# A change to a kernel

A Trainium2 kernel in Tile. Each change is traced through the code before it is run; then its result is given, and at the end why.

## The inputs

From the reference program:

~~~python
D_MODEL = 1024
BATCH = 1
SEQ = 512
DEPTH = 2
HEAD_DIM = 64
BLOCK = 128
A_GROUPS = ((128, 1), (512, 4), (2048, 16))
A_HEADS = 8
A_TOTAL_HEADS = len(A_GROUPS) * A_HEADS
B_Q_HEADS = 8
B_KV_HEADS = 2
B_WINDOW = 128
C_HEADS = 8
C_Q_RANK = 256
C_KV_RANK = 128
C_NOPE = 64
C_ROPE = 32
C_V = 64
ROPE_BASE = 10000.0
REL_BUCKETS = 32
REL_MAX_DIST = 2048
N_REL_HEADS = A_TOTAL_HEADS + B_Q_HEADS
N_BRANCH = 3
BRANCH_WIDTH = 512
D_FF = 2816
CONV_WIDTH = 3
ALPHA = (2 * DEPTH) ** 0.25
BETA = (8 * DEPTH) ** -0.25
LN_EPS = 1e-5
RMS_EPS = 1e-6
NEG = -1e30
A_QKV_COLS = len(A_GROUPS) * 3 * A_HEADS * HEAD_DIM
B_Q_COLS = B_Q_HEADS * HEAD_DIM
B_KV_COLS = 2 * B_KV_HEADS * HEAD_DIM
C_DQ_COLS = C_Q_RANK
C_DKV_COLS = C_KV_RANK + C_ROPE
GATE_COLS = N_BRANCH * D_MODEL
D_IN = IN_SPLITS[-1] + GATE_COLS
kernel_name = "hybrid_dilated_swa_mla_convglu_block"
_drawn_inputs = setup_inputs
def setup_inputs(seed: int = 0) -> dict:
    key = jax.random.key(seed)
    ks = jax.random.split(key, 20)
    f32 = jnp.float32
    nrm = lambda k, shape, scale: jax.random.normal(k, shape, f32) * scale
    return {
        'x': jax.random.normal(ks[0], (BATCH, SEQ, D_MODEL), f32),
        'rel_table': nrm(ks[1], (REL_BUCKETS, N_REL_HEADS), 0.2),
        'w_in': nrm(ks[2], (DEPTH, D_MODEL, D_IN), D_MODEL ** -0.5),
        'b_gate': nrm(ks[3], (DEPTH, GATE_COLS), 0.01),
        'sinks': nrm(ks[4], (DEPTH, B_Q_HEADS), 0.5),
        'q_norm_g': 1.0 + nrm(ks[5], (DEPTH, C_Q_RANK), 0.05),
        'kv_norm_g': 1.0 + nrm(ks[6], (DEPTH, C_KV_RANK), 0.05),
        'w_uq': nrm(ks[7], (DEPTH, C_Q_RANK, C_HEADS * (C_NOPE + C_ROPE)), C_Q_RANK ** -0.5),
        'w_ukv': nrm(ks[8], (DEPTH, C_KV_RANK, C_HEADS * (C_NOPE + C_V)), C_KV_RANK ** -0.5),
        'w_branch': nrm(ks[9], (DEPTH, N_BRANCH, BRANCH_WIDTH, D_MODEL), BRANCH_WIDTH ** -0.5 * BETA),
        'w_out': nrm(ks[10], (DEPTH, D_MODEL, D_MODEL), D_MODEL ** -0.5 * BETA),
        'ln1_g': 1.0 + nrm(ks[11], (DEPTH, D_MODEL), 0.05),
        'ln1_b': nrm(ks[12], (DEPTH, D_MODEL), 0.01),
        'w_ffn_up': nrm(ks[13], (DEPTH, D_MODEL, 2 * D_FF), D_MODEL ** -0.5),
        'conv_w': nrm(ks[14], (DEPTH, CONV_WIDTH, 2 * D_FF), CONV_WIDTH ** -0.5),
        'conv_b': nrm(ks[15], (DEPTH, 2 * D_FF), 0.01),
        'w_ffn_down': nrm(ks[16], (DEPTH, D_FF, D_MODEL), D_FF ** -0.5 * BETA),
        'ln2_g': 1.0 + nrm(ks[17], (DEPTH, D_MODEL), 0.05),
        'ln2_b': nrm(ks[18], (DEPTH, D_MODEL), 0.01),
    }
def setup_inputs(seed=0):
    import zlib
    import numpy as np
    out = dict(_drawn_inputs(seed))
    spreads = {}
    factors = {'rel_table': 8.0,
     'b_gate': 8.0,
     'sinks': 8.0,
     'q_norm_g': 8.0,
     'kv_norm_g': 8.0,
     'w_uq': 2.96,
     'ln1_b': 3.887,
     'conv_b': 8.0,
     'ln2_b': 4.029}
    for name, (base, spread) in spreads.items():
        noise = np.random.default_rng([zlib.crc32(name.encode()), seed]).standard_normal(out[name].shape)
        drawn = base * np.exp(spread * noise) if base else spread * noise
        out[name] = __import__('jax').numpy.asarray(drawn.astype(out[name].dtype))
    for name, factor in factors.items():
        out[name] = (out[name] * factor).astype(out[name].dtype)
    return out
~~~

## The kernel

This version passes the check below.

~~~python
import math
from collections import deque
from contextlib import ExitStack
import numpy as np
import concourse.bass as bass
import concourse.tile as tile
from concourse import mybir
from concourse._compat import with_exitstack
from concourse.masks import make_identity
F32 = mybir.dt.float32
F32R = mybir.dt.float32r
AF = mybir.ActivationFunctionType
ALU = mybir.AluOpType
AX = mybir.AxisListType
DVE = mybir.EngineType.DVE
P = 128
D = 1024
S = 512
KT = D // P
NT = S // P
DEPTH = 2
D_FF = 2816
ALPHA = (2 * DEPTH) ** 0.25
LN_EPS = 1e-5
RMS_EPS = 1e-6
NEG = -1e30
C_SCALE = 96.0 ** -0.5
UNIT = 24 * 0.218
SPAN = 3.5 * UNIT
COL_B = 4608
COL_BKV = COL_B + 512
COL_CQ = COL_BKV + 256
COL_CKV = COL_CQ + 256
COL_G = COL_CKV + 160
TABS = (384, 256, 256, 384)
def dap(base, offset, dims):
    return bass.AP(tensor=base.tensor, offset=base.offset + offset, ap=[list(d) for d in dims])
class Weights:
    AHEAD_LOAD, AHEAD_SPLIT = 4, 2
    def __init__(self, nc, raw_pool, pool, specs):
        self.nc, self.raw_pool, self.pool, self.specs = nc, raw_pool, pool, specs
        self.raw, self.parts = {}, {}
        self.loaded = self.split_to = self.used = 0
    def load(self, upto):
        while self.loaded < min(upto, len(self.specs)):
            raw = self.raw_pool.tile([P, 1024], F32, name="wraw", tag="raw")
            for dst, src in self.specs[self.loaded][2]:
                self.nc.sync.dma_start(dst(raw), src)
            self.raw[self.loaded] = raw
            self.loaded += 1
    def split(self, upto):
        nc = self.nc
        while self.split_to < min(upto, len(self.specs)):
            i = self.split_to
            self.load(i + 1)
            _, n, _, pool = self.specs[i]
            raw = self.raw.pop(i)
            tag = "w" if pool is None else "s"
            hi, lo = ((pool or self.pool).tile([P, 1024], F32R, name=nm, tag=tag) for nm in ("whi", "wlo"))
            nc.scalar.activation(hi[:, :n], raw[:, :n], AF.Copy)
            nc.vector.tensor_tensor(lo[:, :n], raw[:, :n], hi[:, :n].bitcast(F32), ALU.subtract)
            self.parts[i] = (hi, lo)
            self.split_to += 1
    def next(self, key, kts, n):
        i = self.used
        assert self.specs[i][0] == key and self.specs[i][1] == kts * n, (self.specs[i], key)
        self.used += 1
        self.split(i + 1)
        self.load(i + 1 + self.AHEAD_LOAD)
        self.split(i + 1 + self.AHEAD_SPLIT)
        return tuple(a[:, :kts * n].rearrange("p (k n) -> p k n", k=kts) for a in self.parts.pop(i))
class Attention:
    def __init__(self):
        self.queue, self.scored, self.turned = deque(), deque(), deque()
        self.budget = 0.0
        self.span, self.end = SPAN, None
    def step(self):
        more = bool(self.queue)
        if self.turned:
            self.turned.popleft().values()
        if len(self.scored) > (1 if more else 0):
            item = self.scored.popleft()
            item.turn()
            self.turned.append(item)
        if more:
            item = self.queue.popleft()
            item.scores()
            self.scored.append(item)
    def items(self):
        return (*self.queue, *self.scored, *self.turned)
    def left(self):
        return sum(i.cost for i in self.queue) + 0.5 * (len(self.scored) + len(self.turned))
    def gap(self, time):
        if self.end is not None:
            self.end -= time
            self.span = max(self.end, UNIT)
        self.budget = min(self.budget + time * self.left() / self.span, 4.0)
        while self.items() and self.budget > 0.0:
            self.budget -= self.queue[0].cost if self.queue else 0.5
            self.step()
    def drain(self, test=lambda item: True):
        while any(test(i) for i in self.items()):
            self.step()
@with_exitstack
def hybrid_trunk(ctx: ExitStack, tc: tile.TileContext, I, out):
    nc = tc.nc
    cp = ctx.enter_context(tc.tile_pool(name="cp", bufs=1))
    xp = ctx.enter_context(tc.tile_pool(name="xp", bufs=1))
    rawp = ctx.enter_context(tc.tile_pool(name="rawp", bufs=4))
    wp = ctx.enter_context(tc.tile_pool(name="wp", bufs=6))
    sp = ctx.enter_context(tc.tile_pool(name="sp", bufs=22))
    tp = ctx.enter_context(tc.tile_pool(name="tp", bufs=2))
    dp = ctx.enter_context(tc.tile_pool(name="dp", bufs=1, space=bass.MemoryType.DRAM))
    ps = ctx.enter_context(tc.tile_pool(name="ps", bufs=1, space=bass.MemoryType.PSUM))
    def bank(tag, bufs, name):
        return ps.tile([P, 512], F32, name=name, tag=tag, bufs=bufs)
    def mm_bank(name):
        return bank("mm", 3, name)
    def pt_bank(name):
        return bank("pt", 2, name)
    def s_bank(name):
        return bank("sc", 2, name)
    def o_bank(name):
        return bank("o", 1, name)
    def four_banks(name, c):
        if c:
            return [mm_bank(name) if t < 3 else o_bank(name) for t in range(NT)]
        return [s_bank(name) if t < 2 else pt_bank(name) for t in range(NT)]
    def slot(name, dtype=F32):
        return sp.tile([P, 1024], dtype, name=name, tag="s")
    def mm3(o, lh, ll, rh, rl, start, stop):
        nc.tensor.matmul(o, lh, rh, start=start, stop=False)
        nc.tensor.matmul(o, lh, rl, start=False, stop=False)
        nc.tensor.matmul(o, ll, rh, start=False, stop=stop)
    def split_to(hi, lo, src, scale=None):
        if scale is None:
            nc.scalar.activation(hi, src, AF.Copy)
            nc.vector.tensor_tensor(lo, src, hi.bitcast(F32), ALU.subtract)
        else:
            nc.scalar.activation(hi, src, AF.Copy, scale=scale)
            nc.vector.scalar_tensor_tensor(lo, src, scale, hi.bitcast(F32), op0=ALU.mult, op1=ALU.subtract)
    specs = []
    def col_chunk(key, w, row0, ncols_w, c0, n, k0=0, kts=KT, pool=None):
        src = dap(w, row0 * ncols_w + k0 * P * ncols_w + c0, [[ncols_w, P], [P * ncols_w, kts], [1, n]])
        specs.append((key, kts * n, [(lambda r: r[:, :kts * n].rearrange("p (k n) -> p k n", k=kts), src)], pool))
    D_IN = I["w_in"].shape[-1]
    N_UP = 2 * D_FF
    KF = D_FF // P
    HALVES = ((0, 11), (11, 22))
    MIXERS = (0, 1, 2)
    GATES = [(i, f) for i in MIXERS for f in range(KT)]
    GATE_LEAD = 2
    A_JOBS = [(0, 0), (0, 1), (0, 2), (1, 1), (1, 2), (1, 0)]
    def plan(l):
        w_in, r_in = I["w_in"], l * D
        def win(key, c0, n, k0=0, kts=KT, pool=None):
            col_chunk((l, key), w_in, r_in, D_IN, c0, n, k0=k0, kts=kts, pool=pool)
        for k in range(0, KT, 2):
            win(("lat", k), COL_CQ, 416, k, 2, sp if k < 6 else None)
        for j, (hf, g) in enumerate(A_JOBS):
            c0 = g * 1536 + hf * 256
            for k in (0, 4):
                win((j, "v", k), c0 + 1024, 256, k, 4)
            for c in range(2):
                for nm, o in (("q", 0), ("k", 512)):
                    win((j, nm, c), c0 + o + c * P, P)
        win("bk", COL_BKV, P)
        win("bv", COL_BKV + P, P)
        for i in range(4):
            pieces = []
            for kv in range(2):
                src = dap(w_in, r_in * D_IN + COL_B + kv * 256 + i * 64, [[D_IN, P], [P * D_IN, KT], [1, 64]])
                pieces.append((lambda r, o=kv * 64: r.rearrange("p (k n) -> p k n", k=KT)[:, :, o:o + 64], src))
            specs.append(((l, "bq", i), 1024, pieces, None))
        for n in range(len(GATES) + GATE_LEAD):
            if n < len(GATES):
                i, f = GATES[n]
                win(("g", i, f), COL_G + i * D + f * P, P)
            if n >= GATE_LEAD:
                i, f = GATES[n - GATE_LEAD]
                if f % 2 == 0:
                    if i != 1:
                        col_chunk((l, "br", i, f), I["w_branch"], (l * 3 + i) * 512, D, f * P, 256, kts=4)
                        continue
                    pieces = []
                    for h in range(2):
                        src = dap(I["w_branch"], ((l * 3 + i) * 512 + h * 256) * D + f * P,
                                  [[D, 64], [64 * D, 4], [1, 256]])
                        pieces.append((lambda r, o=h * 64: r[o:o + 64].rearrange("p (k n) -> p k n", k=4), src))
                    specs.append(((l, "br", i, f), 1024, pieces, None))
        for c in range(2):
            for k in range(0, KT, 2):
                col_chunk((l, "wo", c, k), I["w_out"], l * D, D, c * 512, 512, k0=k, kts=2, pool=sp if c else None)
        for h0, h1 in HALVES:
            for f in range(h0, h1):
                col_chunk((l, "ug", f), I["w_ffn_up"], l * D, N_UP, f * P, P)
                col_chunk((l, "uv", f), I["w_ffn_up"], l * D, N_UP, D_FF + f * P, P)
            for c in range(2):
                for k in range(h0, h1, 2):
                    col_chunk((l, "dn", c, k), I["w_ffn_down"], l * D_FF, D, c * 512, 512, k0=k,
                              kts=min(2, h1 - k), pool=sp if (h1, c) == (KF, 1) and k >= h1 - 3 else None)
    for l in range(DEPTH):
        plan(l)
    W = Weights(nc, rawp, wp, specs)
    ident = cp.tile([P, P], F32, name="ident")
    make_identity(nc, ident)
    mhalf = cp.tile([P, 2], F32, name="mhalf")
    nc.gpsimd.memset(mhalf, -0.5)
    xin = {}
    for t in range(NT):
        xin[t] = slot(f"xin{t}")
        nc.sync.dma_start(xin[t], I["x"][0, t * P:(t + 1) * P, :])
        if t == 0:
            W.load(4)
    rope_c = cp.tile([P, NT, 32], F32, name="rope_c")
    rope_s = cp.tile([P, NT, 32], F32, name="rope_s")
    nc.sync.dma_start(rope_c, I["rope_c"].rearrange("(t p) f -> p t f", p=P))
    nc.sync.dma_start(rope_s, I["rope_s"].rearrange("(t p) f -> p t f", p=P))
    cmask = cp.tile([P, 512], F32, name="cmask")
    nc.sync.dma_start(cmask, I["cmask"])
    tabs = []
    rel = cp.tile([33, 32], F32, name="rel")
    nc.vector.memset(rel, NEG)
    nc.sync.dma_start(rel[:32], I["rel_table"])
    hots = [slot("hot"), slot("hot")]
    nc.sync.dma_start(hots[0][:33, :896], I["onehot0"])
    nc.sync.dma_start(hots[1][:33, :384], I["onehot1"])
    def make_tables():
        for g, L in enumerate(TABS):
            c0 = sum(TABS[:g % 3])
            p = s_bank("pt_tab")
            nc.tensor.matmul(p[:8, :L], rel[:, g * 8:(g + 1) * 8], hots[g // 3][:33, c0:c0 + L], start=True, stop=True)
            ts_ = tp.tile([8, 384], F32, name="tab", tag="w2", bufs=4)
            nc.vector.tensor_copy(ts_[:, :L], p[:8, :L])
            td = dp.tile([8, L], F32, name=f"tabd{g}")
            nc.sync.dma_start(td, ts_[:, :L])
            rep = dp.tile([P, 8 * L], F32, name=f"rep{g}")
            nc.sync.dma_start(rep, dap(td, 0, [[0, P], [1, 8 * L]]))
            tabs.append(rep)
    def load_bias(g, starts):
        L = TABS[g]
        n = 256 if g in (0, 3) else P
        per = 4 // len(starts)
        b = slot("bias")
        v = b[:, :4 * n].rearrange("p (h k) -> p h k", h=4)
        for a, h0 in enumerate(starts):
            nc.sync.dma_start(v[:, a * per:(a + 1) * per],
                                dap(tabs[g], h0 * L + 127, [[8 * L - 1, P], [L, per], [1, n]]))
        return v
    def new_xT():
        return (xp.tile([P, KT, S], F32R, name="xh", tag="xh"), xp.tile([P, KT, S], F32R, name="xl", tag="xl"))
    def put_xT(xT, t, x_tok):
        late = []
        for half in range(2):
            p = pt_bank("xtp")
            for k in range(4):
                nc.tensor.transpose(p[:, k * P:(k + 1) * P], x_tok[:, (half * 4 + k) * P:(half * 4 + k + 1) * P], ident)
            pv = p.rearrange("p (k n) -> p k n", k=4)
            hi, lo = (a[:, half * 4:half * 4 + 4, t * P:(t + 1) * P] for a in xT)
            nc.scalar.activation(hi, pv, AF.Copy)
            late.append((lo, pv, hi))
        def finish():
            for lo, pv, hi in late:
                nc.vector.tensor_tensor(lo, pv, hi.bitcast(F32), ALU.subtract)
        return finish
    xT = new_xT()
    put_xT(xT, 0, xin.pop(0))()
    def o1(o, w, c0, xT, gap, cols=slice(0, S)):
        wh, wl = w
        for k in range(KT):
            mm3(o, wh[:, k, c0:c0 + P], wl[:, k, c0:c0 + P], xT[0][:, k, cols], xT[1][:, k, cols],
                k == 0, k == KT - 1)
            if k == KT // 2 - 1:
                gap(UNIT / 2)
    def rsqrt(r, v, eps):
        nc.gpsimd.tensor_scalar(r, v, eps, None, op0=ALU.add)
        nc.gpsimd.tensor_tensor(r, r, mhalf[:, :r.shape[-1]], ALU.pow)
    def ln_stats(y, st, c):
        nc.vector.bn_stats(st[:, c, :], y[:, c * 512:(c + 1) * 512])
    def ln(y, st, g_bc, b_bc):
        mv = tp.tile([P, 4], F32, name="mv", tag="mv", bufs=4)
        nc.vector.bn_aggr(mv[:, 0:2], st)
        rsqrt(mv[:, 3:4], mv[:, 1:2], LN_EPS)
        nc.vector.scalar_tensor_tensor(y, y, mv[:, 0:1], g_bc, op0=ALU.subtract, op1=ALU.mult)
        nc.vector.scalar_tensor_tensor(y, y, mv[:, 3:4], b_bc, op0=ALU.mult, op1=ALU.add)
    def new_stats(n):
        return [tp.tile([P, 2, 6], F32, name="st", tag="st", bufs=4) for _ in range(n)]
    def bcast(src, off, n, t):
        nc.sync.dma_start(t, dap(src, off, [[0, P], [1, n]]))
    x_dram = None
    for l in range(DEPTH):
        att = Attention()
        gap = att.gap
        vecs = cp.tile([P, 5, 44], F32, name="vecs", tag="vecs", bufs=2)
        bg2 = cp.tile([P, 24], F32, name="bg2", tag="bg2", bufs=2)
        vr = slot("vr")[:44, :640].rearrange("p (a b) -> p a b", a=5)
        nc.gpsimd.memset(vr, 0.0)
        nc.sync.dma_start(vr[:, 0:3, :], I["conv_w"][l].rearrange("w (t f) -> t w f", f=P))
        nc.sync.dma_start(vr[:, 3, :], I["conv_b"][l].rearrange("(t f) -> t f", f=P))
        nc.sync.dma_start(vr[:24, 4, :], I["b_gate"][l].rearrange("(t f) -> t f", f=P))
        def make_vectors():
            p = pt_bank("vecp")
            for i in range(5):
                nc.tensor.transpose(p[:, i * 44:(i + 1) * 44], vr[:, i, :], ident[:44, :44])
            nc.scalar.activation(vecs, p[:, :220].rearrange("p (a b) -> p a b", a=5), AF.Copy)
            nc.scalar.mul(bg2, vecs[:, 4, :24], 0.5)
        qg = cp.tile([P, 384], F32, name="qg", tag="qg")
        bcast(I["q_norm_g"], l * 256, 256, qg[:, :256])
        bcast(I["kv_norm_g"], l * 128, 128, qg[:, 256:])
        sink = cp.tile([P, 2, 8], F32, name="sink", tag="sink")
        bcast(I["sinks"], l * 8, 8, sink[:, 0])
        nc.vector.tensor_scalar(sink[:, 1], sink[:, 0], -1.0, None, op0=ALU.mult)
        wl = [W.next((l, ("lat", k)), 2, 416) for k in range(0, KT, 2)]
        latT = [sp.tile([P, 2, S], F32R, name="latT", tag="s") for _ in range(3)]
        kr = cp.tile([P, NT, 32], F32, name="kr", tag="kr")
        def rope(dst, src, t, heads):
            c = rope_c[:, t, None, :].to_broadcast([P, heads, 32])
            s_ = rope_s[:, t, None, :].to_broadcast([P, heads, 32])
            r = tp.tile([P, 2, 2, 32], F32, name="rp", tag="rp")[:, :, :heads, :]
            nc.vector.tensor_tensor(r[:, 0], src, c, ALU.mult)
            nc.vector.tensor_tensor(r[:, 1, :, :16], src[:, :, 16:], s_[:, :, :16], ALU.mult)
            nc.vector.tensor_tensor(r[:, 1, :, 16:], src[:, :, :16], s_[:, :, 16:], ALU.mult)
            nc.vector.tensor_tensor(dst, r[:, 0], r[:, 1], ALU.add)
        for t in range(NT):
            if t + 1 in xin:
                put_xT(xT, t + 1, xin.pop(t + 1))()
            p = mm_bank("latp")
            for k in range(KT):
                mm3(p[:, :416], xT[0][:, k, t * P:(t + 1) * P], xT[1][:, k, t * P:(t + 1) * P],
                    wl[k // 2][0][:, k % 2, :], wl[k // 2][1][:, k % 2, :], k == 0, k == KT - 1)
            sq = tp.tile([P, 384], F32, name="sq", tag="w2", bufs=4)
            rs = tp.tile([P, 6], F32, name="rs", tag="rs")
            nc.scalar.activation(sq[:, :256], p[:, :256], AF.Square, scale=1.0 / 16.0, accum_out=rs[:, 0:1])
            nc.scalar.activation(sq[:, 256:], p[:, 256:384], AF.Square, scale=128.0 ** -0.5, accum_out=rs[:, 1:2])
            rsqrt(rs[:, 4:6], rs[:, 0:2], RMS_EPS)
            nc.vector.scalar_tensor_tensor(sq[:, :256], p[:, :256], rs[:, 4:5], qg[:, :256], op0=ALU.mult, op1=ALU.mult)
            nc.vector.scalar_tensor_tensor(sq[:, 256:], p[:, 256:384], rs[:, 5:6], qg[:, 256:], op0=ALU.mult, op1=ALU.mult)
            rope(kr[:, t, None, :], p[:, None, 384:416], t, 1)
            q = s_bank("latq")
            for i in range(3):
                nc.tensor.transpose(q[:, i * P:(i + 1) * P], sq[:, i * P:(i + 1) * P], ident)
            for i in range(3):
                split_to(latT[i][:, 0, t * P:(t + 1) * P], latT[i][:, 1, t * P:(t + 1) * P], q[:, i * P:(i + 1) * P])
        o_dram = [dp.tile([S, 512], F32, name=f"o_dram{i}", tag=f"o_dram{i}") for i in range(3)]
        def load_oT(i):
            res = [(slot("oth", F32R).rearrange("p (k n) -> p k n", k=2),
                    slot("otl", F32R).rearrange("p (k n) -> p k n", k=2)) for _ in range(2)]
            for a in range(2):
                od = slot("od").rearrange("p (k n) -> p k n", k=2)
                if i:
                    nc.sync.dma_start(od, dap(o_dram[i], a * 2 * P * S, [[S, P], [P * S, 2], [1, S]]))
                    split_to(*res[a], od)
                    continue
                nc.sync.dma_start(od, dap(o_dram[i], a * 2 * P * 512, [[512, P], [P * 512, 2], [1, 512]]))
                for t in range(2):
                    p = pt_bank("otp")
                    for k in range(4):
                        nc.tensor.transpose(p[:, k * P:(k + 1) * P], od[:, t, k * P:(k + 1) * P], ident)
                    ts_ = slice((2 * a + t) * P, (2 * a + t + 1) * P)
                    for h in range(2):
                        split_to(res[h][0][:, :, ts_], res[h][1][:, :, ts_],
                                 p[:, h * 256:(h + 1) * 256].rearrange("p (k n) -> p k n", k=2))
            return res
        class Item:
            def __init__(self, job, t):
                self.job, self.t = job, t
                self.cost, self.mixer = job.cost(t), job.mixer
            def scores(self):
                j, t = self.job, self.t
                nk = len(j.keys(t))
                n = nk * P
                self.sb = tp.tile([P, 512], F32, name="sb", tag="sb", bufs=4) if nk <= 2 else slot("sb")
                self.st = j.stats(t, self)
                v = self.sb[:, :2 * n].rearrange("p (h k) -> p h k", h=2)
                k0 = j.keys(t)[0] * P
                if j.joint:
                    p = s_bank("scp")
                    pp = [p[:, h * n:(h + 1) * n] for h in range(2)]
                    mm3(p[:, :2 * n], *j.qk_joint(slice(t * P, (t + 1) * P), slice(k0, k0 + n)), True, True)
                else:
                    pp = [s_bank("scp")[:, :n] for _ in range(2)]
                    ops = [j.qk(h, slice(t * P, (t + 1) * P), slice(k0, k0 + n)) for h in range(2)]
                    for a, b, first, last in ((0, 2, True, False), (0, 3, False, False), (1, 2, False, True)):
                        for p, o in zip(pp, ops):
                            nc.tensor.matmul(p, o[a], o[b], start=first, stop=last)
                for h in range(2):
                    nc.vector.tensor_tensor_reduce(v[:, h, :], pp[h], j.bias(h, nk), -j.scale, j.floor(h),
                                                   ALU.add, ALU.min, self.st[:, h:h + 1])
                for h in range(2):
                    nc.scalar.activation(v[:, h, :], v[:, h, :], AF.Exp, bias=self.st[:, h:h + 1], scale=-1.0,
                                         accum_out=self.st[:, 2 + h:3 + h])
            def turn(self):
                nt = 2 * len(self.job.keys(self.t))
                self.job.normalize(self, nt // 2 * P)
                self.p = []
                for a0 in range(0, nt, 4):
                    m = min(4, nt - a0)
                    p = pt_bank("ptp")
                    for a in range(a0, a0 + m):
                        nc.tensor.transpose(p[:, (a - a0) * P:(a - a0 + 1) * P], self.sb[:, a * P:(a + 1) * P], ident)
                    q = slot("pT", F32R).rearrange("p (a n) -> p a n", a=2)
                    split_to(q[:, 0, :m * P], q[:, 1, :m * P], p[:, :m * P])
                    self.p.append(q)
            def values(self):
                j, t = self.job, self.t
                keys = j.keys(t)
                nk = len(keys)
                o = o_bank("op")
                for h in range(2):
                    for a, kt in enumerate(keys):
                        q, c = self.p[(h * nk + a) // 4], (h * nk + a) % 4 * P
                        (ph, pl), v = (q[:, i, c:c + P] for i in range(2)), j.vv[kt // j.vt][:, kt % j.vt, j.vh + h]
                        if j.direct:
                            mm3(o[:64, h * P:(h + 1) * P], v[:, 0], v[:, 1], ph, pl, a == 0, a == nk - 1)
                        else:
                            v = v.rearrange("p a d -> p (a d)")
                            nc.tensor.matmul(o[:, h * P:(h + 1) * P], ph, v, start=a == 0, stop=False)
                            nc.tensor.matmul(o[:, h * P:(h + 1) * P], pl, v, start=False, stop=a == nk - 1)
                if j.direct:
                    ot = tp.tile([P, 2, P], F32, name="ot", tag="ot", bufs=3)[:64]
                    nc.scalar.activation(ot, o[:64, :2 * P].rearrange("p (h n) -> p h n", h=2), AF.Copy)
                    nc.gpsimd.dma_start(dap(o_dram[j.mixer], j.c * P * S + t * P, [[S, 64], [64 * S, 2], [1, P]]), ot)
                else:
                    j.finish(t, self, o)
        def halves(h, q, k, qs, ks):
            b = slice(h * 64, h * 64 + 64)
            return q[b, 0, qs], q[b, 1, qs], k[b, 0, ks], k[b, 1, ks]
        def block_diagonal(src):
            parts = []
            for nm in ("kh", "kl"):
                a = slot(nm, F32R).rearrange("p (h n) -> p h n", h=2)
                nc.gpsimd.memset(a[64:, 0, :].bitcast(F32), 0.0)
                nc.gpsimd.memset(a[:64, 1, :].bitcast(F32), 0.0)
                parts.append(a)
            for h in range(2):
                b = slice(h * 64, h * 64 + 64)
                hi, lo = (a[b, h, :].rearrange("p (r i) -> p r i", r=4) for a in parts)
                split_to(hi, lo, src[b])
            return parts
        class JobA:
            scale, mixer, direct = 1.0, 0, False
            def __init__(self, hf, g, c, bv, vv):
                self.hf, self.g, self.c, self.bv, self.vv = hf, g, c, bv, vv
                self.joint = g > 0
                self.vt, self.vh = 2, 2 * c
            def normalize(self, item, n):
                pass
            def keys(self, t):
                return ([t - 1, t] if t else [t]) if self.g == 0 else [t]
            def cost(self, t):
                return 0.4 + 0.3 * len(self.keys(t))
            def stats(self, t, item):
                item.row = tp.tile([P, 132], F32, name="row", tag="row", bufs=4)
                return item.row[:, P:]
            def qk(self, h, qs, ks):
                return halves(h, self.q, self.k, qs, ks)
            def qk_joint(self, qs, ks):
                return self.q[:, 0, qs], self.q[:, 1, qs], self.k[0][:, :, ks], self.k[1][:, :, ks]
            def bias(self, h, nk):
                v = self.bv[:, 2 * self.c + h, :]
                return v if nk == 2 or self.g else v[:, P:]
            def floor(self, h):
                return 3.0e38
            def finish(self, t, item, o):
                nc.vector.tensor_reduce(item.row[:, :P].rearrange("p (h d) -> p h d", h=2),
                                        o[:, :2 * P].rearrange("p (h a d) -> p h d a", h=2, a=2), axis=AX.X, op=ALU.add)
                first, step = (t * P, 1) if self.g == 0 else (t, 4)
                nc.gpsimd.dma_start(dap(arow[self.hf], (self.g * S + first) * 264 + self.c * 132,
                                        [[step * 264, P], [1, 132]]), item.row)
        def project_a(l, j):
            hf, g = A_JOBS[j]
            vv = [slot("vv", F32R).rearrange("p (t h a d) -> p t h a d", t=2, h=4, a=2) for _ in range(2)]
            pv = [mm_bank("vp").rearrange("p (t c) -> p t c", t=2) for _ in range(2)]
            def tok(a, k, t):
                return a[:, k, t::4] if g else a[:, k, t * P:(t + 1) * P]
            w = [W.next((l, (j, "v", k)), 4, 256) for k in (0, 4)]
            for t in range(NT):
                for k in range(KT):
                    mm3(pv[t // 2][:, t % 2, :], tok(xT[0], k, t), tok(xT[1], k, t),
                        w[k // 4][0][:, k % 4, :], w[k // 4][1][:, k % 4, :], k == 0, k == KT - 1)
                if t % 2:
                    v = vv[t // 2].rearrange("p t h a d -> p (t h) a d")
                    split_to(v[:, :, 0, :], v[:, :, 1, :], pv[t // 2].rearrange("p t (h d) -> p (t h) d", h=4))
                gap(UNIT / 2)
            if not tabs:
                make_tables()
            if j == 0:
                make_vectors()
            bv = load_bias(g, (hf * 4,))
            for c in range(2):
                job = JobA(hf, g, c, bv, vv)
                for nm in ("q", "k"):
                    w = W.next((l, (j, nm, c)), KT, P)
                    p = mm_bank("qkp")
                    o1(p, w, 0, xT, gap)
                    if g and nm == "k":
                        job.k = block_diagonal(p.rearrange("p (i r) -> p r i", r=4))
                        gap(UNIT / 2)
                        continue
                    r = slot(nm, F32R).rearrange("p (a n) -> p a n", a=2)
                    setattr(job, nm, r)
                    src, dh, dl = p[:, :], r[:, 0, :], r[:, 1, :]
                    if g:
                        src = src.rearrange("p (i r) -> p r i", r=4)
                        dh, dl = (a.rearrange("p (r i) -> p r i", r=4) for a in (dh, dl))
                    split_to(dh, dl, src, 0.125 if nm == "q" else None)
                    gap(UNIT / 2)
                att.queue.extend(Item(job, t) for t in range(NT))
            if j % 3 == 2:
                att.queue.extend(Combine(hf, t) for t in range(NT))
        class JobB(JobA):
            g, mixer, joint, direct, vt, vh = 0, 1, False, True, NT, 0
            def __init__(self, i, bv, kv):
                self.i = self.c = i
                self.bv = bv
                self.k, self.vv = kv
            def stats(self, t, item):
                return tp.tile([P, 4], F32, name="bst", tag="bst", bufs=6)
            def bias(self, h, nk):
                v = self.bv[:, 2 * h + self.i % 2, :]
                return v if nk == 2 else v[:, P:]
            def floor(self, h):
                hd = 4 * h + self.i
                return sink[:, 1, hd:hd + 1]
            def normalize(self, item, n):
                st = item.st
                sm = tp.tile([P, 2], F32, name="sm", tag="sm")
                nc.vector.tensor_tensor(sm, sink[:, 0, self.i::4], st[:, 0:2], ALU.add)
                nc.scalar.activation(sm, sm, AF.Exp)
                nc.vector.tensor_tensor(st[:, 2:4], st[:, 2:4], sm, ALU.add)
                scale_rows(item, n)
            def project(self, l):
                p = mm_bank("qkp")
                o1(p, W.next((l, "bq", self.i), KT, P), 0, xT, gap)
                self.q = slot("q", F32R).rearrange("p (a n) -> p a n", a=2)
                split_to(self.q[:, 0, :], self.q[:, 1, :], p[:, :], 0.125)
                gap(UNIT / 2)
        def scale_rows(item, n):
            st = item.st
            nc.vector.reciprocal(st[:, 0:2], st[:, 2:4])
            for h in range(2):
                v = item.sb[:, h * n:(h + 1) * n]
                nc.vector.tensor_scalar(v, v, st[:, h:h + 1], None, op0=ALU.mult)
        def project_bkv(l):
            w = W.next((l, "bk"), KT, P)
            kk = slot("bk", F32R).rearrange("p (a n) -> p a n", a=2)
            vv = slot("bv", F32R).rearrange("p (t h a d) -> p t h a d", t=4, h=2, a=2)
            p = mm_bank("qkp")
            o1(p, w, 0, xT, gap)
            split_to(kk[:, 0, :], kk[:, 1, :], p[:, :])
            gap(UNIT / 2)
            p = mm_bank("vp")
            o1(p, W.next((l, "bv"), KT, P), 0, xT, gap)
            v_T = tp.tile([P, S], F32, name="v_T", tag="w2", bufs=4)
            nc.scalar.activation(v_T, p, AF.Copy)
            gap(UNIT / 2)
            p = pt_bank("vtp")
            for t in range(NT):
                nc.tensor.transpose(p[:, t * P:(t + 1) * P], v_T[:, t * P:(t + 1) * P], ident)
            v = vv.rearrange("p t h a d -> p (t h) a d")
            split_to(v[:, :, 0, :], v[:, :, 1, :], p.rearrange("p (t d) -> p t d", d=64))
            return kk, [vv]
        class JobC:
            scale, mixer, joint, direct, vt, vh = C_SCALE, 2, False, True, NT, 0
            def __init__(self, c):
                self.c = c
                self.q = {}
            def normalize(self, item, n):
                scale_rows(item, n)
            def keys(self, t):
                return list(range(t + 1))
            def cost(self, t):
                return 0.4 + 0.3 * len(self.keys(t))
            def stats(self, t, item):
                return tp.tile([P, 4], F32, name="bst", tag="bst", bufs=6)
            def qk(self, h, qs, ks):
                q = self.q[qs.start // P]
                return q[:96, 0, h, :], q[:96, 1, h, :], self.kh[:96, h, ks], self.kl[:96, h, ks]
            def bias(self, h, nk):
                return cmask[:, 512 - nk * P:]
            def floor(self, h):
                return 3.0e38
            def load(self, l):
                raw = tp.tile([P, 640], F32, name="craw", tag="cw", bufs=5)
                nc.sync.dma_start(raw[:, :384].rearrange("p (k n) -> p k n", k=2),
                                  dap(I["w_uq"], l * 256 * 768 + self.c * 192, [[768, P], [P * 768, 2], [1, 192]]))
                nc.sync.dma_start(raw[:, 384:640], dap(I["w_ukv"], l * 128 * 1024 + self.c * 256, [[1024, P], [1, 256]]))
                self.w = tuple(tp.tile([P, 640], F32R, name=n, tag="cw", bufs=5) for n in ("cwh", "cwl"))
                split_to(self.w[0][:, :640], self.w[1][:, :640], raw[:, :640])
        class ProjectC:
            cost, mixer = 0.6, 2
            def __init__(self, l, job, t):
                self.l, self.job, self.t = l, job, t
            def scores(self):
                j, t = self.job, self.t
                if t == 0:
                    j.kh, j.kl = (slot(n, F32R).rearrange("p (h n) -> p h n", h=2) for n in ("ckh", "ckl"))
                    j.vv = [slot("cv", F32R).rearrange("p (t h a d) -> p t h a d", t=4, h=2, a=2)]
                q = [a[:, :384].rearrange("p (k n) -> p k n", k=2) for a in j.w]
                u = [a[:, 384:640] for a in j.w]
                ts_ = slice(t * P, (t + 1) * P)
                p = mm_bank("cp")
                for k in range(2):
                    mm3(p[:, :192], latT[k][:, 0, ts_], latT[k][:, 1, ts_], q[0][:, k, :], q[1][:, k, :],
                        k == 0, k == 1)
                mm3(p[:, 192:448], latT[2][:, 0, ts_], latT[2][:, 1, ts_], u[0], u[1], True, True)
                self.qk = qk = tp.tile([P, 2, 2, 96], F32, name="cqk", tag="w2", bufs=4)
                pq = p[:, :192].rearrange("p (h f) -> p h f", h=2)
                pk = p[:, 192:448].rearrange("p (h f) -> p h f", h=2)
                nc.scalar.activation(qk[:, 0, :, :64], pq[:, :, :64], AF.Copy)
                nc.scalar.activation(qk[:, 1, :, :64], pk[:, :, :64], AF.Copy)
                rope(qk[:, 0, :, 64:], pq[:, :, 64:], t, 2)
                nc.gpsimd.tensor_copy(qk[:, 1, :, 64:], kr[:, t, None, :].to_broadcast([P, 2, 32]))
                split_to(j.vv[0][:, t, :, 0, :], j.vv[0][:, t, :, 1, :], pk[:, :, 64:])
            def turn(self):
                j, t = self.job, self.t
                ts_ = slice(t * P, (t + 1) * P)
                z = pt_bank("cz")
                for i in range(2):
                    for h in range(2):
                        nc.tensor.transpose(z[:96, (2 * i + h) * P:(2 * i + h + 1) * P], self.qk[:, i, h, :], ident)
                zv = z[:96].rearrange("p (h n) -> p h n", h=4)
                q = j.q[t] = tp.tile([P, 2, 2, P], F32R, name="cq", tag="cq", bufs=2)
                split_to(q[:96, 0], q[:96, 1], zv[:, 0:2])
                split_to(j.kh[:96, :, ts_], j.kl[:96, :, ts_], zv[:, 2:4])
            def values(self):
                if self.t == 1 and self.job.c < 3:
                    jobs_c[self.job.c + 1].load(self.l)
        arow = [dp.tile([3, S, 264], F32, name=f"arow{h}", tag=f"arow{h}") for h in range(2)]
        class Combine:
            cost, mixer = 0.6, 0
            def __init__(self, hf, t):
                self.hf, self.t = hf, t
            def scores(self):
                pass
            def turn(self):
                self.ct = sp.tile([P, 3, 264], F32, name="ct", tag="s")
                nc.sync.dma_start(self.ct, dap(arow[self.hf], self.t * P * 264, [[264, P], [S * 264, 3], [1, 264]]))
            def values(self):
                ct = self.ct.rearrange("p g (r n) -> p g r n", r=2)
                nm, lv = (ct[:, :, :, c:c + 2].rearrange("p g r h -> p (g r) h") for c in (P, P + 2))
                mx = tp.tile([P, 2, 4], F32, name="cmx", tag="cmx")
                def over_groups(z):
                    return z.rearrange("p (g a) h -> p a h g", g=3)
                def each_group(z):
                    return z.rearrange("p (a h) -> p a h", a=2)[:, None].to_broadcast([P, 3, 2, 2])
                w = tp.tile([P, 2, 6, 2], F32, name="cw_", tag="cw_")
                wg = w[:, 0].rearrange("p (g a) h -> p g a h", g=3)
                nc.vector.tensor_reduce(mx[:, 0].rearrange("p (a h) -> p a h", a=2), over_groups(nm), axis=AX.X, op=ALU.min)
                nc.vector.tensor_tensor(wg, each_group(mx[:, 0]), nm.rearrange("p (g a) h -> p g a h", g=3), ALU.subtract)
                nc.scalar.activation(w[:, 0], w[:, 0], AF.Exp)
                nc.vector.tensor_tensor(w[:, 1], w[:, 0], lv, ALU.mult)
                nc.vector.tensor_reduce(mx[:, 1].rearrange("p (a h) -> p a h", a=2), over_groups(w[:, 1]), axis=AX.X, op=ALU.add)
                nc.vector.reciprocal(mx[:, 0], mx[:, 1])
                nc.vector.tensor_tensor(wg, wg, each_group(mx[:, 0]), ALU.mult)
                ov = ct[:, :, :, :P].rearrange("p g r n -> p (g r) n").rearrange("p a (h d) -> p a h d", h=2)
                nc.vector.tensor_tensor(ov, ov, w[:, 0][:, :, :, None].to_broadcast([P, 6, 2, 64]), ALU.mult)
                ot = tp.tile([P, 256], F32, name="ot", tag="ot", bufs=3)
                o2 = ot.rearrange("p (r n) -> p r n", r=2)
                nc.vector.tensor_tensor(o2, ct[:, 0, :, :P], ct[:, 1, :, :P], ALU.add)
                nc.vector.tensor_tensor(o2, o2, ct[:, 2, :, :P], ALU.add)
                nc.gpsimd.dma_start(o_dram[0][self.t * P:(self.t + 1) * P, self.hf * 256:(self.hf + 1) * 256], ot)
        jobs_c = [JobC(c) for c in range(4)]
        for j in range(len(A_JOBS)):
            project_a(l, j)
        kv = project_bkv(l)
        for i in range(4):
            if i % 2 == 0:
                bv = load_bias(3, (i, 4 + i))
            job = JobB(i, bv, kv)
            job.project(l)
            att.queue.extend(Item(job, t) for t in range(NT))
        jobs_c[0].load(l)
        for job in jobs_c:
            pc, items = ([cls(*a, job, t) for t in range(NT)] for cls, a in ((ProjectC, (l,)), (Item, ())))
            att.queue.extend((pc[0], pc[1], items[0], pc[2], items[1], pc[3], items[2], items[3]))
        att.end = 20 * UNIT
        mg = [slot(f"mg{a}").rearrange("p (f n) -> p f n", f=2) for a in range(4)]
        mhl, oT, gs = [], {}, {}
        for n in range(len(GATES) + GATE_LEAD):
            if n < len(GATES):
                i, f = GATES[n]
                pg = mm_bank("gp")
                o1(pg, W.next((l, ("g", i, f)), KT, P), 0, xT, gap)
                gs[n] = tp.tile([P, S], F32, name="gs", tag="w2", bufs=4)
                nc.scalar.activation(gs[n], pg, AF.Tanh, bias=bg2[:, i * KT + f:i * KT + f + 1], scale=0.5)
                gap(UNIT / 2)
                if f == GATE_LEAD - 1:
                    att.drain(lambda item: item.mixer == i)
                    oT[i] = load_oT(i)
            if n < GATE_LEAD:
                continue
            n -= GATE_LEAD
            i, f = GATES[n]
            if f % 2 == 0:
                wb = W.next((l, "br", i, f), 4, 256)
            pb = mm_bank("bp")
            b0 = (f % 2) * P
            for k in range(4):
                hi, lo = (a[:, k % 2, :] for a in oT[i][k // 2])
                mm3(pb, wb[0][:, k, b0:b0 + P], wb[1][:, k, b0:b0 + P], hi, lo, k == 0, k == 3)
            acc, g = mg[f // 2][:, f % 2, :], gs.pop(n)
            if i == MIXERS[0]:
                nc.vector.scalar_tensor_tensor(acc, g, 1.0, pb, op0=ALU.add, op1=ALU.mult)
            else:
                nc.vector.scalar_tensor_tensor(g, g, 1.0, pb, op0=ALU.add, op1=ALU.mult)
                nc.vector.tensor_tensor(acc, acc, g, ALU.add)
            if i == MIXERS[2]:
                if f % 2 == 0:
                    mhl.append([slot(nm, F32R).rearrange("p (f n) -> p f n", f=2) for nm in ("mh", "ml")])
                split_to(mhl[f // 2][0][:, f % 2, :], mhl[f // 2][1][:, f % 2, :], acc, 0.5)
            gap(UNIT / 2)
        gb = [slot("lng"), slot("lnb")]
        bcast(I["ln1_g"], l * D, D, gb[0])
        bcast(I["ln1_b"], l * D, D, gb[1])
        xT = new_xT()
        x1, st = [], new_stats(NT)
        for t in range(NT):
            x1.append(slot("x1"))
            nc.sync.dma_start(x1[t], I["x"][0, t * P:(t + 1) * P, :] if l == 0 else x_dram[t * P:(t + 1) * P, :])
        def out_proj(p, t, w, k):
            for kk in range(2):
                hi, lo = (a[:, kk, t * P:(t + 1) * P] for a in mhl[k // 2])
                mm3(p, hi, lo, w[0][:, kk, :], w[1][:, kk, :], k + kk == 0, k + kk == KT - 1)
        def residual(t, c, p):
            cs = slice(c * 512, (c + 1) * 512)
            nc.vector.scalar_tensor_tensor(x1[t][:, cs], x1[t][:, cs], ALPHA, p, op0=ALU.mult, op1=ALU.add)
            ln_stats(x1[t], st[t], c)
        pp = four_banks("wop", 0)
        for k in range(0, KT, 2):
            w = W.next((l, "wo", 0, k), 2, 512)
            for t in range(NT):
                out_proj(pp[t], t, w, k)
        for t in range(NT):
            residual(t, 0, pp[t])
        ws = [W.next((l, "wo", 1, k), 2, 512) for k in range(0, KT, 2)]
        pp = four_banks("wop", 1)
        with tc.manual_schedule(engines={DVE}):
            late = None
            for t in range(NT):
                for w, k in zip(ws, range(0, KT, 2)):
                    out_proj(pp[t], t, w, k)
                residual(t, 1, pp[t])
                if late and t < NT - 1:
                    late()
                ln(x1[t], st[t], *gb)
                if t == NT - 1:
                    late()
                late = put_xT(xT, t, x1[t])
            late()
        gb = [slot("lng"), slot("lnb")]
        bcast(I["ln2_g"], l * D, D, gb[0])
        bcast(I["ln2_b"], l * D, D, gb[1])
        def conv(p, ft, name):
            c = tp.tile([P, S], F32, name=name, tag="w2", bufs=4)
            w = [vecs[:, i, ft:ft + 1] for i in range(4)]
            nc.scalar.activation(c, p, AF.Identity, scale=w[2], bias=w[3])
            nc.vector.scalar_tensor_tensor(c[:, 1:], p[:, :S - 1], w[1], c[:, 1:], op0=ALU.mult, op1=ALU.add)
            nc.vector.scalar_tensor_tensor(c[:, 2:], p[:, :S - 2], w[0], c[:, 2:], op0=ALU.mult, op1=ALU.add)
            return c
        if l + 1 < DEPTH:
            x_dram = dp.tile([S, D], F32, name="x_dram")
        for hi_, (h0, h1) in enumerate(HALVES):
            hT = {}
            def glu(f, cg, cv):
                nc.scalar.activation(cg, cg, AF.Silu)
                nc.vector.tensor_tensor(cv, cv, cg, ALU.mult)
                hT[f] = sp.tile([P, 2, S], F32R, name="hT", tag="s")
                split_to(hT[f][:, 0, :], hT[f][:, 1, :], cv)
            def pair(f):
                return (("ug", f), ("uv", KF + f))
            start = h0
            if h0 == 0:
                start = 2
                us = [(W.next((l, key, f), KT, P), s_bank("up") if i < 2 else mm_bank("up"), ft)
                      for i, (f, (key, ft)) in enumerate((f, z) for f in range(2) for z in pair(f))]
                for cols in (slice(0, 256), slice(256, 512)):
                    for w, p, _ in us:
                        o1(p[:, cols], w, 0, xT, gap, cols=cols)
                cs = [conv(p, ft, "cgv") for _, p, ft in us]
                for f in range(2):
                    glu(f, *cs[2 * f:2 * f + 2])
            for f in range(start, h1):
                cs = []
                for key, ft in pair(f):
                    w, p = W.next((l, key, f), KT, P), mm_bank("up")
                    o1(p, w, 0, xT, gap)
                    cs.append(conv(p, ft, "cgv"))
                glu(f, *cs)
            def down(p, t, w, k):
                for kk in range(k, min(k + 2, h1)):
                    h = hT[kk]
                    mm3(p, h[:, 0, t * P:(t + 1) * P], h[:, 1, t * P:(t + 1) * P], w[0][:, kk - k, :], w[1][:, kk - k, :],
                        kk == h0, kk == h1 - 1)
            for c in range(2):
                pp = four_banks("dnp", c)
                cs = slice(c * 512, (c + 1) * 512)
                ks = list(range(h0, h1, 2))
                tail = h0 > 0 and c == 1
                for k in ks[:-4] if tail else ks:
                    w = W.next((l, "dn", c, k), min(2, h1 - k), 512)
                    for t in range(NT):
                        down(pp[t], t, w, k)
                if h0 == 0:
                    for t in range(NT):
                        nc.vector.scalar_tensor_tensor(x1[t][:, cs], x1[t][:, cs], ALPHA, pp[t],
                                                       op0=ALU.mult, op1=ALU.add)
                elif c == 0:
                    st = new_stats(NT)
                    for t in range(NT):
                        nc.vector.tensor_tensor(x1[t][:, cs], x1[t][:, cs], pp[t], ALU.add)
                        ln_stats(x1[t], st[t], 0)
                else:
                    ws = [(W.next((l, "dn", c, k), min(2, h1 - k), 512), k) for k in ks[-4:]]
                    more = l + 1 < DEPTH
                    if more:
                        xT = new_xT()
                    with tc.manual_schedule(engines={DVE}):
                        late = None
                        for t in range(NT):
                            for w, k in ws:
                                down(pp[t], t, w, k)
                            nc.vector.tensor_tensor(x1[t][:, cs], x1[t][:, cs], pp[t], ALU.add)
                            ln_stats(x1[t], st[t], 1)
                            if late:
                                late()
                            ln(x1[t], st[t], *gb)
                            rows = (x_dram if more else out[0])[t * P:(t + 1) * P, :]
                            (nc.gpsimd if more else nc.sync).dma_start(rows, x1[t])
                            late = put_xT(xT, t, x1[t]) if more else None
                        if late:
                            late()
    assert W.used == len(specs)
_INS = ['x', 'rel_table', 'w_in', 'b_gate', 'sinks', 'q_norm_g', 'kv_norm_g', 'w_uq', 'w_ukv', 'w_branch', 'w_out',
        'ln1_g', 'ln1_b', 'w_ffn_up', 'conv_w', 'conv_b', 'w_ffn_down', 'ln2_g', 'ln2_b']
def _bucket(n):
    n = np.maximum(n, 0)
    scaled = np.log(np.maximum(n, 1).astype(np.float32) / 16) / math.log(2048 / 16)
    large = 16 + (scaled * 16).astype(np.int32)
    return np.where(n < 16, n, np.minimum(large, 31))
def _constants():
    c, hots = {}, []
    for g, L in enumerate(TABS):
        i = np.arange(L)
        near, top, mult, every = ((255, 128, 1, 1), (127, 127, 4, 1), (127, 127, 4, 4), (255, 127, 1, 1))[g]
        n = near - i
        valid = (n >= 0) & (n <= top) & (n % every == 0)
        oh = np.zeros((33, L), np.float32)
        oh[_bucket(n * mult)[valid], i[valid]] = 1.0
        oh[32, ~valid] = 1.0
        hots.append(oh)
    c["onehot0"] = np.concatenate(hots[:3], 1)
    c["onehot1"] = hots[3]
    pos = np.arange(S, dtype=np.float32)
    inv = np.float32(10000.0) ** (-np.arange(0, 32, 2, dtype=np.float32) / np.float32(32))
    ang = pos[:, None] * inv[None, :]
    cos, sin = np.cos(ang), np.sin(ang)
    c["rope_c"] = np.concatenate([cos, cos], 1).astype(np.float32)
    c["rope_s"] = np.concatenate([-sin, sin], 1).astype(np.float32)
    m = np.zeros((P, 512), np.float32)
    m[:, 384:] = np.where(np.arange(P)[None, :] <= np.arange(P)[:, None], 0.0, NEG)
    c["cmask"] = m
    return c
def kernel(**inputs):
    import concourse.bacc as _bacc
    from concourse.bass_utils import run_bass_kernel_spmd as _run
    nc = _bacc.Bacc("TRN2", target_bir_lowering=False, num_devices=1)
    arrays, args = {}, {}
    for name, a in list((n, inputs[n]) for n in _INS) + list(_constants().items()):
        a = np.ascontiguousarray(a)
        arrays[f"in_{name}_dram"] = a
        args[name] = nc.dram_tensor(f"in_{name}_dram", a.shape, mybir.dt.from_np(a.dtype), kind="ExternalInput").ap()
    o = nc.dram_tensor("out_0_dram", (1, S, D), F32, kind="ExternalOutput").ap()
    with tile.TileContext(nc, schedule_with_timeline_sim=True) as tc:
        hybrid_trunk(tc, args, o)
    r = _run(nc, [arrays], core_ids=[0])
    return r.results[0]["out_0_dram"]
~~~

## The check

Each version is built for the chip and then run in the instruction-level simulator with its race detector on. The run must end, and the outputs must be finite and agree with the reference within bounds. A version can fail by a data race, a semaphore race, a deadlock, NaN or inf, wrong values, a read of memory that it has not written, or a refusal by the build. The simulator fills memory that was never written with NaN and refuses most reads of bytes that still belong to an earlier tile. Tile gives a tile its slot at its first write; tiles of one tag take their slots in the order in which the code first writes them, while other ready work may be reordered; a deadlock over slots is found when the kernel is built. The race detector takes semaphore waits and drains, with what follows from them, as order. Queue order serves between TensorE's matmuls and transposes, except in the row-tile case below; on another engine it does not order a compute instruction's write after an earlier compute instruction's read, whatever the distance. It also counts as data races, when nothing orders them, two engines on one PSUM bank and 32-partition quadrant, reads included; two matmuls from different row tiles of one tiling mode into one bank and quadrant; and two Pool instructions in which different Q7 cores both read or both write the same 16 partitions, the cores being counted from each operand's start partition. A wait on an engine's compute instruction covers its earlier compute instructions. Most reads of SBUF or PSUM bytes last written under another tensor's name are refused, padding included.

## Change 1, to the kernel above

~~~diff
--- before.py
+++ after.py
@@ -156,7 +156,7 @@
         def win(key, c0, n, k0=0, kts=KT, pool=None):
             col_chunk((l, key), w_in, r_in, D_IN, c0, n, k0=k0, kts=kts, pool=pool)
         for k in range(0, KT, 2):
-            win(("lat", k), COL_CQ, 416, k, 2, sp if k < 6 else None)
+            win(("lat", k), COL_CQ, 416, k, 2, sp if k < (4 if l else 0) else None)
         for j, (hf, g) in enumerate(A_JOBS):
             c0 = g * 1536 + hf * 256
             for k in (0, 4):
~~~

### Trace

1. The diff has one hunk, in `plan`. The pool of the four `("lat", k)` chunks changes from `sp if k < 6 else None` to `sp if k < (4 if l else 0) else None`. For l=0 the bound is 0, so k=0, 2, 4, 6 all get None. For l=1 the bound is 4, so k=0 and 2 stay in `sp`, and k=4 and 6 get None. Tags touched: "w" of `wp` (bufs=6) and "s" of `sp` (bufs=22). Keys, sizes (2*416=832 columns) and DMA sources do not change.

2. Destination of the split. `tag = "w" if pool is None else "s"` and `(pool or self.pool).tile([P, 1024], F32R, ...)` run for both "whi" and "wlo". Each chunk therefore takes two slots of its tag. Both tags hold [P, 1024] 4-byte tiles, so shapes and byte totals stay the same, and `next` asserts only key and kts*n = 832, which still hold. No space or operand question arises.

3. Layer 0, first trips. `W.next(lat 0)` runs `split(1)`, `load(5)`, `split(3)`, so specs 0, 1 and 2 are split. That is six "w" tiles: hi and lo of lat 0, 2 and 4. Nothing else writes tag "w" earlier, and `wp` is now full at 6 of 6. `W.next(lat 2)` runs `split(4)`: the whi of lat 6 is the 7th tile and its wlo the 8th. Later calls add the v chunks of job 0, tiles 9 to 12.

4. Question: what frees a slot for the 7th tile? Tile releases a tile after all its accessors. The list `wl = [W.next(...) for k in range(0, KT, 2)]` keeps all four chunks, and `wl[k // 2][0][:, k % 2, :]` is read for every t in 0..3. The last reader of wl[0] is the t=3 matmul group at k=1. The tiles of wl[1] and wl[2] are likewise read up to t=3, at k=3 and k=5. So no "w" slot comes free before t=3 has reached at least k=1.

5. Question: can reordering run the k=0..5 matmuls of all four t first, letting lat 0 go before lat 6 is written? Each t takes `p = mm_bank("latp")`, tag "mm" with bufs=3. Tokens t=0, 1, 2 can occupy the three banks and stop before k=6. The bank of t=3 is the fourth tile of that tag, so it needs an earlier latp to be released.

6. The release of the t=0 bank depends on its readers: the two Square activations, the two `scalar_tensor_tensor` calls and `rope`. Those read the finished sum, after k=6 and 7, which use wl[3]. The same holds for t=1 and t=2. No other "mm" tile comes before them, so all three banks belong to unfinished groups.

7. Closing the chain: the write of lat 6 hi waits for a "w" slot; that waits for the t=3 readers; t=3's first matmul waits for an "mm" bank; that waits for a latp group to finish; that group reads lat 6 hi. This is a cycle no schedule can break, since the first writes of one tag keep code order and both tags are exhausted. It is a slot deadlock in layer 0, met when the build allocates slots.

8. Could the raw side alter this? `rawp` has 4 buffers, and lat 6's raw is the fourth load, present from `W.load(4)`. Its data is available; only the destination slot is missing. `load(5)` waits for raw 0, freed once spec 0 is split, so that side does not block.

9. Layer 1, briefly. lat 4 and 6 hold four "w" slots through the lat loop. The lookahead after `W.next(lat 6)` splits two v chunks, four more tiles: the first pair fits, the second waits for a lat pair to be released. The lat matmuls need nothing from that waiting pair, so other ready work can proceed and release it. The `sp` demand only falls there. No separate fault is seen, though layer 0 is met first.

10. Weighing: the finding of step 7 rests on eight tiles that must coexist in six slots, with three PSUM banks for four tokens removing the only way round. It is certain on every schedule and comes before any value is computed. The forecast is a deadlock found at the build.

Verdict before the run: it deadlocks (chance of passing: 3 in 100).

### Result

The version deadlocked.

~~~text
DeadlockException: Deadlock detected!
Tile whi_159 (needed by I-161, InstActivation from kernel.py::60) is waiting for a slot of tag 'w' of pool 'wp' (bufs=6); all of that tag's slots are held by whi_143, whi_149, whi_153, wlo_144, wlo_150, wlo_154.
Tile qg_9847 (needed by I-9848, InstDMACopy from kernel.py::289) is waiting for a slot of tag 'qg' (without tag= or offset=, a tile's tag is its name) of pool 'cp' (bufs=1); all of that tag's slots are held by qg_137.
Tile sink_9850 (needed by I-9851, InstDMACopy from kernel.py::289) is waiting for a slot of tag 'sink' (without tag= or offset=, a tile's tag is its name) of pool 'cp' (bufs=1); all of that tag's slots are held by sink_140.
Tile wraw_169 (needed by I-170, InstDMACopy from kernel.py::48) is waiting for a slot of tag 'raw' of pool 'rawp' (bufs=4); all of that tag's slots are held by wraw_147, wraw_157, wraw_163, wraw_93.
Tile latp_365 (needed by I-366, InstMatmult from kernel.py::132) is waiting for a slot of tag 'mm' of pool 'ps' (bufs=3); all of that tag's slots are held by latp_193, latp_255, latp_317.
Tile cwh_5133 (needed by I-5135, InstActivation from kernel.py::137) is waiting for a slot of tag 'cw' of pool 'tp' (bufs=5); all of that tag's slots are held by craw_5130, cwh_3814, cwh_4692, cwl_3815, cwl_4693.
If the tiles on a line above must be live at the same time, raise bufs= for their tag or give some of them another tag.
  line 874, in kernel: with tile.TileContext(nc, schedule_with_timeline_sim=True) as tc:
~~~

## Trying a fix

Step 7 found it: whi_159 is lat 6's hi in layer 0, the seventh "w" tile against bufs=6, and latp_365 is the t=3 bank behind latp_193, latp_255 and latp_317. Bound 2 returns only lat 0 to `sp`, leaving six.

~~~diff
--- before.py
+++ after.py
@@ -157,5 +157,5 @@
             col_chunk((l, key), w_in, r_in, D_IN, c0, n, k0=k0, kts=kts, pool=pool)
         for k in range(0, KT, 2):
-            win(("lat", k), COL_CQ, 416, k, 2, sp if k < (4 if l else 0) else None)
+            win(("lat", k), COL_CQ, 416, k, 2, sp if k < (4 if l else 2) else None)
         for j, (hf, g) in enumerate(A_JOBS):
             c0 = g * 1536 + hf * 256
~~~

In layer 0 the pairs of lat 2, 4 and 6 fill exactly six "w" slots, so every token can finish. The split v chunks of job 0 wait for those pairs, but no lat matmul needs them. The `sp` load is four tiles below the passing kernel's. Layer 1 keeps four lat tiles in "w", which leaves the first v pair room. The remaining risk is a hidden slot wait in layer 1; values do not change. Chance of passing: 91 in 100.

The patched version passed the check.

The run confirms that six layer-0 latent tiles in "w" and two in `sp` let the build place every tile and the outputs agree; the patched version was not run on a chip. It cures the fault, giving up only the move of lat 0 in layer 0. Lat 2 and 4 there, and lat 4 in layer 1, stay in "w". No other place needs mending.

## Why change 1 failed

The rule comes from the message: a tile waits until a slot of its tag is free. With an order of first writes fixed by the code, a tile whose slot depends on a reader that itself waits for that tile, directly or through a slot of another tag, can never be placed. Here the readers at t=3 wait for an "mm" bank, and every bank is held by a group that still needs lat 6.

Before the change, `k < 6` left only lat 6 in "w", two slots, and four for the two v chunks split ahead.

On a simulator or off it, no value is involved, only slots.

On a chip. The build stops while the instructions are being ordered, so no program exists and nothing reaches a chip.

The trace in hindsight. Steps 3, 5, 6 and 7 decide it and hold: the calls `split(1)` and `split(3)` make six tiles, `split(4)` makes the 7th and 8th, and three banks serve four tokens. Step 9 puts both v splits after `W.next(lat 6)`, while the call for lat 4 already splits the first; its count of four tiles stands. Its view that layer 1 has no fault of its own is borne out: the patched version keeps `4 if l`, so its two latent pairs in "w" do not deadlock there. Step 8 treated only `load(5)`; a later raw load also waits, likely because lat 6, unsplit, keeps its raw buffer.

To carry over. When a change moves preloaded weight tiles between pool tags, count the tiles that must live together through the whole consuming loop against that tag's bufs. Then check whether the PSUM banks let every trip start before the last tile is written.
